# A change to a kernel

A Trainium2 kernel in raw Bass. Each change is traced through the code before it is run; then its result is given, and at the end why.

## The inputs

From the reference program:

~~~python
D_MODEL = 1024
BATCH = 1
SEQ = 512
DEPTH = 2
N_A = DEPTH // 2
N_B = DEPTH - N_A
POOL_WINDOWS = (2, 4, 8, 16)
POOL_GROUPS = len(POOL_WINDOWS)
GROUP_W = D_MODEL // POOL_GROUPS
MLA_HEADS = 8
QK_NOPE = 128
QK_ROPE = 64
V_HEAD = 128
Q_RANK = 768
KV_RANK = 256
ROPE_THETA = 10000.0
ATTN_SCALE = 1.0 / math.sqrt(QK_NOPE + QK_ROPE)
Q_BLOCK = 128
PEER_HEADS = 8
N_KEYS = 128
N_EXPERTS = N_KEYS * N_KEYS
PEER_TOPK = 16
PEER_DQ = 256
PEER_DHALF = PEER_DQ // 2
TOKEN_CHUNK = 128
PLE_DIM = 256
EPS = 1e-6
kernel_name = 'yoco_pool_mla_peer_ple_trunk'
_drawn_inputs = setup_inputs
def setup_inputs(seed: int = 0) -> dict:
    key = jax.random.key(seed)
    ks = jax.random.split(key, 24)
    f32 = jnp.float32
    def nrm(k, shape, fan_in):
        return jax.random.normal(k, shape, f32) * (fan_in ** -0.5)
    def gain(k, shape):
        return 1.0 + 0.02 * jax.random.normal(k, shape, f32)
    D = D_MODEL
    return {
        'x': jax.random.normal(ks[0], (BATCH, SEQ, D), f32),
        'p': jax.random.normal(ks[1], (DEPTH, BATCH, SEQ, PLE_DIM), f32),
        'positions': jax.random.randint(ks[2], (BATCH, 1), 0, 1024, jnp.int32) + jnp.arange(SEQ, dtype=jnp.int32)[None, :],
        'mix_norm': gain(ks[3], (DEPTH, D)),
        'ffn_norm': gain(ks[4], (DEPTH, D)),
        'pool_w': nrm(ks[5], (N_A, POOL_GROUPS, GROUP_W, GROUP_W), GROUP_W),
        'pool_scale': gain(ks[6], (N_A, D)),
        'kv_in_norm': gain(ks[7], (D,)),
        'w_dkv': nrm(ks[8], (D, KV_RANK + QK_ROPE), D),
        'kv_norm': gain(ks[9], (KV_RANK,)),
        'w_ukv': nrm(ks[10], (KV_RANK, MLA_HEADS * (QK_NOPE + V_HEAD)), KV_RANK),
        'w_dq': nrm(ks[11], (N_B, D, Q_RANK), D),
        'q_norm': gain(ks[12], (N_B, Q_RANK)),
        'w_uq': nrm(ks[13], (N_B, Q_RANK, MLA_HEADS * (QK_NOPE + QK_ROPE)), Q_RANK),
        'w_o': nrm(ks[14], (N_B, MLA_HEADS * V_HEAD, D), MLA_HEADS * V_HEAD),
        'peer_wq': nrm(ks[15], (DEPTH, D, PEER_HEADS * PEER_DQ), D),
        'peer_keys': nrm(ks[16], (DEPTH, PEER_HEADS, 2, N_KEYS, PEER_DHALF), PEER_DHALF),
        'peer_u': nrm(ks[17], (DEPTH, N_EXPERTS, D), D),
        'peer_v': nrm(ks[18], (DEPTH, N_EXPERTS, D), PEER_HEADS),
        'ple_norm': gain(ks[19], (DEPTH, D)),
        'ple_wg': nrm(ks[20], (DEPTH, D, D), D),
        'ple_wp': nrm(ks[21], (DEPTH, PLE_DIM, D), PLE_DIM),
        'final_norm': gain(ks[22], (D,)),
    }
def setup_inputs(seed=0):
    import zlib
    import numpy as np
    out = dict(_drawn_inputs(seed))
    spreads = {}
    factors = {'kv_in_norm': 8.0, 'kv_norm': 7.98, 'q_norm': 8.0, 'ple_norm': 7.437, 'final_norm': 2.819}
    for name, (base, spread) in spreads.items():
        noise = np.random.default_rng([zlib.crc32(name.encode()), seed]).standard_normal(out[name].shape)
        drawn = base * np.exp(spread * noise) if base else spread * noise
        out[name] = __import__('jax').numpy.asarray(drawn.astype(out[name].dtype))
    for name, factor in factors.items():
        out[name] = (out[name] * factor).astype(out[name].dtype)
    return out
~~~

## The kernel

This version passes the check below. Parts that the changes do not touch are left out, as marked.

~~~python
import numpy as np
import concourse.bass as bass
from concourse import mybir
from contextlib import ExitStack
F32 = mybir.dt.float32
BF16 = mybir.dt.bfloat16
I32 = mybir.dt.int32
U32 = mybir.dt.uint32
ALU = mybir.AluOpType
ACT = mybir.ActivationFunctionType
AX = mybir.AxisListType.X
P = 128
S, D, DEPTH = 512, 1024, 2
NC = S // P
DB = D // P
PAIRS = DEPTH * NC
WINDOWS = (2, 4, 8, 16)
GW = D // len(WINDOWS)
H, NOPE, ROPE, VH = 8, 128, 64, 128
HEAD_PAIRS = H // 2
HALF = ROPE // 2
QR, KVR = 768, 256
SCALE = 1.0 / float(np.sqrt(NOPE + ROPE))
PH, TOPK = 8, 16
KSEL = PH * TOPK
NEXP = P * P
PLE = 256
EPS = 1e-6
LOW = -3.0e38
RING = 2
PIECE = 2048
GROUP = 2
SLOTS = 9
DIAGS = 7
GATHERS = PAIRS * KSEL
LATE = 12
NEAR = 3 * D // 2
RANKED = 2
# ... lines 39 to 44 stand in the diff
FULL_ROWS, SHORT = 4, 4
FULL = FULL_ROWS * TOPK
CANDS = FULL + (TOPK - FULL_ROWS) * SHORT
G_KV, G_MIX1, G_PLE, G_CKV, G_Q = 0, DB, 2 * DB, 4 * DB, 4 * DB + KVR // P
G_MIX0 = G_Q + QR // P
G_FFN0 = G_MIX0 + DB
G_WIDTH = G_FFN0 + DB
# ... lines 52 to 67 left out
PLACED = [
# ... lines 69 to 146 left out
def incs(stage, g0, n):
    second = 1 if n == 2 else 0
    return {
        "pool": dict(normed=n, t_filled=n, t_copied=n, x_ready=n, pooled=n - 1, b_copied=0 if g0 else 1),
        "fnorm": dict(normed=n, hp_ready=n, t_filled=n if g0 else 2, t_copied=n if g0 else 2, gain_spread=1),
        **{name: dict(idx_ready=1) for name in RANKS},
        "latent": dict(normed=2 * n, hat_ready=n, t_filled=n + 1, t_copied=n + 1, m_copied=1, b_copied=1),
        "keys": dict(m_copied=2, b_copied=2),
        "dq": dict(normed=n, m_copied=1, b_copied=1, t_filled=n, t_copied=n),
        "uq": dict(m_copied=1, b_copied=1),
        "uqp": dict(m_copied=1, b_copied=1, t_filled=n, t_copied=n),
        "heads": dict(m_copied=2),
        "wo": dict(x_ready=n),
        "residual": dict(x_ready=1),
        "enorm": dict(normed=n, hat_ready=n, t_filled=n, t_copied=n),
# ... lines 162 to 168 stand in the diff
    }.get(stage, {})
def totals():
    count, at = {}, {}
    for st in SCHEDULE:
        at[st[:2]] = dict(count)
        for name, n in incs(*st).items():
            count[name] = count.get(name, 0) + n
    return at, count
AT, TOTAL = totals()
EMBED_GROUPS = [g0 for s, g0, n in SCHEDULE if s == "add"]
KEY_GROUPS = [g0 for i, (s, g0, n) in enumerate(SCHEDULE) if s == "asks0" and (g0 == 0 or any(
# ... lines 180 to 184 left out
def before(name, stage, g0):
    return AT[stage, g0].get(name, 0)
# ... lines 187 to 200 left out
    for (name, g0, i), n in PIECES.items():
        kept = [groups for kept_name, groups in KEPT if name == kept_name and g0 in groups and i < 4]
        held = HELD.get((name, i), ((), None, None))
        if kept or g0 in held[0]:
# ... lines 205 to 220 left out
def placed_parts(g):
    placed = [[] for _ in range(KSEL)]
    for name, g0, n, units in PLACED[g][0]:
        st = name, g0, n
        first = PARTS[st] - len(units)
        for i, unit in enumerate(units):
            placed[unit].append((st, first + i))
# ... lines 228 to 234 stand in the diff
def adds_on_dve(n):
    return DVE_DONE[n + 1]
def adds_on_pe(n):
    return n + 1 - DVE_DONE[n + 1]
def dots_and_adds():
    dots, adds, done, late = [], {}, 0, []
# ... lines 241 to 246 left out
    for n in range(GATHERS):
# ... lines 248 to 261 left out
def added_by(n):
    return ADDS[max(m for m in DVE_ADDED if m <= n)]
def run_between(stages, gather, close_pair=None):
    running, spread = {}, []
    def step():
        if spread:
            (stage, g0, n), part = spread[0]
            ended = next(running[stage, g0, n], "ended")
            if ended != STEP:
                assert part < PARTS[stage, g0, n] - 1 or ended == "ended", (stage, part)
                spread.clear()
# ... lines 273 to 277 left out
        stage, g0, n = st
# ... lines 279 to 299 left out
def trunk(nc, consts, pools, gcols, gains, positions, x, pT, uv, near, far, weights, keys, out):
    ctx = ExitStack()
    with ctx:
        def sb(name, shape, dt=F32):
            return ctx.enter_context(nc.sbuf_tensor(name, shape, dt))
        def sem(name):
            return ctx.enter_context(nc.semaphore(name))
        W2 = GROUP * P
        X = sb("X", [P, NC, D])
# ... lines 309 to 320 left out
        HP = sb("HP", [P, D])
        A = sb("A", [P, 2, D])
        TT = sb("TT", [P, DB, W2])
        TU = sb("TU", [P, DB, W2])
        SC = sb("SC", [P, PIECE])
# ... lines 326 to 332 left out
        slot = [sb(f"slot{i}", [P, 2 * D]) for i in range(SLOTS)]
        places = {"ring": ring, "slot": slot, "extra": extra, "KV": [KV[:, i * PIECE:(i + 1) * PIECE] for i in range(4)],
                  "KT": [KT[:, :, 2 * P:4 * P]]}
        diag = [sb(f"diag{i}", [P, P]) for i in range(DIAGS)]
# ... lines 337 to 340 left out
        gate = sb("gate", [P, RANKED, KSEL])
# ... lines 342 to 346 left out
        half_f = sb("half_f", [P, 2, KSEL])
        shifted = sb("shifted", [P, PH, TOPK])
        gsum = sb("gsum", [P, PH])
        grec = sb("grec", [P, PH])
        amax = sb("amax", [P, NC * H])
        nmax = sb("nmax", [P, NC * H])
        asum = sb("asum", [P, NC * H])
# ... lines 354 to 362 stand in the diff
        inv = cst[:, C_INV:C_INV + HALF]
        eps = cst[:, C_EPS:C_EPS + 1]
        def ps(name, width):
            return ctx.enter_context(nc.psum_tensor(name, [P, width], F32))
        acc = ps("acc", D)
        M = ps("M", D)
        T = ps("T", D)
        B = ps("B", D)
        MB = (M, B)
        blocks = "p (b t) -> p b t"
        sq_out = A[:, 1, D // 2:D].bitcast(BF16)
# ... lines 374 to 392 left out
        cst_loaded, cols_loaded = sem("cst_loaded"), sem("cols_loaded")
        rows_of_gains_loaded, scale_spread = sem("rows_of_gains_loaded"), sem("scale_spread")
        pools_loaded, positions_loaded, one_ready = sem("pools_loaded"), sem("positions_loaded"), sem("one_ready")
        zeros_ready, pe_warmed = sem("zeros_ready"), sem("pe_warmed")
        later_pools_loaded = sem("later_pools_loaded")
        half_pooled, half_ready = sem("half_pooled"), sem("half_ready")
        x_loaded = [sem(f"x_loaded{c}") for c in range(NC)]
        w_loaded = {"ring": [sem(f"ring_loaded{i}") for i in range(RING)],
                    "KV": [sem(f"kept_loaded{i}") for i in range(4)], "KT": [sem("held_loaded")],
                    "extra": [sem(f"extra_loaded{i}") for i in range(3)],
                    "slot": [sem(f"slot_loaded{i}") for i in range(SLOTS)]}
        keys_loaded = sem("keys_loaded")
        pt_loaded = sem("pt_loaded")
        gain_spread = sem("gain_spread")
        weights_used, last_embedded = sem("weights_used"), sem("last_embedded")
        normed = sem("normed")
        hat_ready, hp_ready, x_ready = sem("hat_ready"), sem("hp_ready"), sem("x_ready")
        t_filled = sem("t_filled")
        t_copied, m_copied, b_copied = sem("t_copied"), sem("m_copied"), sem("b_copied")
        squared, mixed, pooled = sem("squared"), sem("mixed"), sem("pooled")
        att_scored, att_maxed, att_exped = sem("att_scored"), sem("att_maxed"), sem("att_exped")
        att_normed, att_turned, att_copied, att_out = (sem("att_normed"), sem("att_turned"),
                                                       sem("att_copied"), sem("att_out"))
        gate_shifted, gate_exped = sem("gate_shifted"), sem("gate_exped")
        idx_ready, gate_ready = sem("idx_ready"), sem("gate_ready")
        rows_loaded = [sem(f"rows_loaded{i}") for i in range(SLOTS)]
        dotted_or_added, gelued, weighted = sem("dotted_or_added"), sem("gelued"), sem("weighted")
        diag_ready, pe_added = sem("diag_ready"), sem("pe_added")
        out_ready, out_stored = sem("out_ready"), sem("out_stored")
# ... lines 422 to 427 stand in the diff
        late_rows = ([ring[i // 4][:, 512 * (i % 4):512 * (i % 4) + 512] for i in range(4 * RING)] +
                     [SC[:, 512 * i:512 * i + 512] for i in range(4)])
        late_loaded = [sem(f"late_loaded{i}") for i in range(LATE)]
        def weight_of(n):
            late = n - (GATHERS - LATE)
            return best[:, 0, late:late + 1] if late >= 0 else w[:, n % SLOTS:n % SLOTS + 1]
        def used(name, g0, i):
            return PIECES[name, g0, i] + 1
        def norm_number(stage, g0, i=0):
            return before("normed", stage, g0) + i
        block = ctx.enter_context(nc.Block())
        @block.sync
        def _(sp):
            sp.dma_start(X[:, 0, :], x[0:P, :]).then_inc(x_loaded[0], 16)
# ... lines 442 to 446 left out
            for (name, g0, i), n in PIECES.items():
                if name == "ple_wp":
                    width, c = GROUP * P, g0 % NC
                    if groups:
                        sp.wait_ge(weights_used, last_wp)
                    if g0 < PAIRS - GROUP:
                        normed_by = "fnorm", g0 + GROUP
                        sp.wait_ge(t_filled, before("t_filled", *normed_by) + GROUP)
# ... lines 455 to 457 left out
                if had is not None and not there:
                    sp.wait_ge(weights_used, had + 1)
# ... lines 460 to 473 left out
                if n == FIRST_PIECES - 1:
                    sp.dma_start(KV[:, 4 * P:12 * P], pools[:, 4 * P:12 * P]).then_inc(later_pools_loaded, 16)
                    sp.dma_start(pos_i[:], positions).then_inc(positions_loaded, 16)
                    for c in range(1, NC):
                        sp.dma_start(X[:, c, :], x[c * P:(c + 1) * P, :]).then_inc(x_loaded[c], 16)
# ... lines 479 to 481 left out
        def _(pool):
            nc.gpsimd.memset(diag[0][:], 0.0).then_inc(zeros_ready, 1)
            nc.gpsimd.memset(rooted[:, :], 1.0).then_inc(one_ready, 1)
            for g in range(PAIRS):
                for k in range(KSEL):
                    if k in ranks_of(g):
                        pool.wait_ge(idx_ready, before("idx_ready", ranks_of(g)[k], g) + 1)
                    n, s = g * KSEL + k, (g * KSEL + k) % SLOTS
                    if n < SLOTS:
                        if s >= FIRST_SLOT:
                            pool.wait_ge(weights_used, s - FIRST_SLOT + 2)
                    elif on_dve(n - SLOTS):
                        pool.wait_ge(dotted_or_added, ADDS[n - SLOTS])
                    else:
                        pool.wait_ge(pe_added, adds_on_pe(n - SLOTS))
                    width = 2 * D if n < GATHERS - LATE else NEAR
                    nc.gpsimd.indirect_dma_start(
                        out=slot[s][:, 0:width], out_offset=None, in_=uv[g // NC] if n < GATHERS - LATE else near,
                        in_offset=bass.IndirectOffsetOnAxis(ap=idx[:, g % RANKED, k:k + 1], axis=0),
# ... lines 501 to 507 stand in the diff
                    in_offset=bass.IndirectOffsetOnAxis(ap=idx[:, (PAIRS - 1) % RANKED, k:k + 1], axis=0),
                ).then_inc(late_loaded[i], 16)
        @block.tensor
        def _(pe):
            def piece(name, g0, i):
                where, h, loads, _, _ = HOMES[PIECES[name, g0, i]]
                pe.wait_ge(w_loaded[where][h], 16 * (loads + 1))
                return places[where][h]
            def transposes(src, n, width=P, at=0):
                for b in range(n):
                    last = nc.tensor.transpose(T[0:width, at + b * P:at + (b + 1) * P],
                                               src[:, b * width:(b + 1) * width], ident)
                return last
# ... lines 521 to 526 left out
            def products(g0, n, name, pieces, lhsT, kb, cols, at=lambda i: i * 256):
                for i in pieces:
# ... lines 529 to 533 left out
                    last.then_inc(weights_used, 1)
# ... lines 535 to 538 left out
            def warm(times, dst=M, by=diag[0][:]):
                for _ in range(times):
                    last = nc.tensor.matmul(dst[:, 0:P], by, by, start=True, stop=True)
                return last
            def spread(dst, row):
                for half in range(2):
                    at = ROWS + 2 * row + half
# ... lines 546 to 549 left out
            def gain_stage(g, n):
                pe.wait_ge(m_copied, before("m_copied", "gain", g))
                spread(M, 3).then_inc(gain_spread, 1)
                yield
            def renorm_stage(g, n):
                pe.wait_ge(t_copied, before("t_copied", "renorm", g))
                spread(T, 1 + g // NC).then_inc(gain_spread, 1)
                yield
                yield
                pe.wait_ge(hp_ready, before("hp_ready", "renorm", g) + 1)
            def pool_stage(g0, n):
                if g0 == 0:
# ... lines 562 to 566 left out
                    spread(acc, 1).then_inc(gain_spread, 1)
                yield
                for i in range(n):
# ... lines 570 to 583 left out
                    last.then_inc(t_filled, 1)
# ... lines 585 to 601 left out
                    last.then_inc(pooled if i < n - 1 else weights_used, 1)
            def fnorm_stage(g0, n):
                if g0 == 0:
# ... lines 605 to 607 left out
                    for half in range(2):
                        pe.wait_ge((half_ready, x_ready)[half], 1)
                        transposes(X[:, 0, half * 512:half * 512 + 512], 4, at=half * 512).then_inc(t_filled, 1)
# ... lines 611 to 615 left out
                spread(M, 1 + g0 // NC).then_inc(gain_spread, 1)
# ... lines 617 to 621 left out
            def asks_stage(half, g0, n):
                stage, width = f"asks{half}", n * P
                lo = place_of(g0) * P
# ... lines 625 to 641 left out
                def scores(p):
# ... lines 643 to 648 left out
                    for i in range(n):
                        for e in range(2):
                            at = (p % 2) * 512 + (2 * i + e) * P
# ... lines 652 to 664 left out
            def latent_stage(g0, n):
                t0 = before("t_copied", "latent", g0)
# ... lines 667 to 705 left out
            def dq_stage(g0, n):
# ... lines 707 to 710 left out
                for i in range(n):
# ... lines 712 to 714 left out
                    transposes(A[:, i, :], QR // P).then_inc(t_filled, 1)
            def uq_stage(g0, n):
                pe.wait_ge(t_copied, before("t_copied", "uq", g0))
                wait_mb("uq", g0)
                for q in range(4):
                    wp = piece("w_uq_nope", g0, q)
                    for e in range(2):
                        if e:
                            yield STEP
                        at = (2 * (q % 2) + e) * W2
# ... lines 725 to 728 left out
                    last.then_inc(weights_used, 1)
                    yield
            def uqp_stage(g0, n):
# ... lines 732 to 735 left out
                for i in range(n):
# ... lines 737 to 739 left out
                    transposes(qpe[i], H, ROPE).then_inc(t_filled, 1)
# ... lines 741 to 789 left out
            def enorm_stage(g0, n):
                for i in range(n):
# ... lines 792 to 794 left out
                    transposes(A[:, i, :], DB).then_inc(t_filled, 1)
            def gates_stage(g0, n):
                pe.wait_ge(t_copied, before("t_copied", "gates", g0))
                wait_mb("gates", g0, n)
                for i in range(4):
# ... lines 800 to 804 left out
                    last.then_inc(weights_used, 1)
                    yield
            def half_product(ch, i, wp):
                half, k0 = i // 2, 4 * (i % 2)
                for k in range(4):
                    last = nc.tensor.matmul(MB[ch][:, half * 512:half * 512 + 512],
                                            TT[:, k0 + k, ch * P:(ch + 1) * P], wp[:, k * 512:k * 512 + 512],
                                            start=(k0 + k == 0), stop=(k0 + k == DB - 1))
                return last
            def wp_stage(g0, n):
                pe.wait_ge(b_copied, before("b_copied", "wp", g0))
                wp = piece("ple_wp", g0 - 1, 0)
                for half in range(2):
                    if half:
                        yield STEP
                    last = product(B[:, half * 512:half * 512 + 512], pt, 1, wp[:, half * 1024:half * 1024 + 1024],
                                   2, 512)
                last.then_inc(last_embedded, 1)
                yield
# ... lines 824 to 837 stand in the diff
                wait_mb("add", g0, n)
                wp = piece("ple_wp", g0, 0)
                for i in range(n):
                    if i:
                        yield STEP
                    for half in range(2):
                        last = product(MB[i][:, half * 512:half * 512 + 512], pt, i,
                                       wp[:, half * 1024:half * 1024 + 1024], 2, 512)
                last.then_inc(weights_used, 1)
                yield
            stages = dict(pool=pool_stage, fnorm=fnorm_stage, asks0=lambda g, n: asks_stage(0, g, n),
# ... lines 849 to 851 left out
                          gain=gain_stage, renorm=renorm_stage)
            def gather(n):
                if on_dve(n):
                    return
                g, k = divmod(n, KSEL)
                mine = [m for m in range(g * KSEL, (g + 1) * KSEL) if not on_dve(m)]
                if n == mine[0] and g:
                    pe.wait_ge(x_ready, before("x_ready", "residual", g - 1) + 1)
                s = n % SLOTS
                pe.wait_ge(diag_ready, adds_on_pe(n))
                whole = [m for m in mine if m < GATHERS - LATE]
                for half in range(2 if n in whole else 1):
# ... lines 864 to 870 stand in the diff
                if n >= GATHERS - WARM_LAST:
                    warm(2, M, ident)
            run_between(stages, gather)
        @block.scalar
        def _(act):
            def norms(stage, g0, srcs, width, i=0):
                n = norm_number(stage, g0, i)
                for j, src in enumerate(srcs):
# ... lines 879 to 881 left out
                    nc.scalar.activation(sq_out[:, 0:width], src, ACT.Square, accum_out=ss[:, n + j:n + j + 1]
# ... lines 883 to 886 left out
                nc.scalar.activation(rms[:, n:n + len(srcs)], ss[:, n:n + len(srcs)], ACT.Sqrt, bias=eps,
                                     scale=1.0 / width).then_inc(normed, len(srcs))
# ... lines 889 to 895 left out
            def gain_stage(g, n):
                yield
                act.wait_ge(gain_spread, before("gain_spread", "gain", g) + 1)
                act.wait_ge(weights_used, used("ple_wg", 2, 2))
                nc.scalar.activation(final_gain, M[:, :], ACT.Copy).then_inc(m_copied, 1)
            def fnorm_stage(g0, n):
# ... lines 902 to 906 left out
                for i in range(n):
                    yield
                    act.wait_ge(t_filled, before("t_filled", "fnorm", g0) + i + 1)
                    lo = place_of(g0 + i) * P
                    nc.scalar.activation(TT[:, :, lo:lo + P], T[:, :].rearrange(blocks, t=P), ACT.Copy
                                         ).then_inc(t_copied, 1)
            def asks_stage(half, g0, n):
                stage = f"asks{half}"
                for p in range(4):
                    yield
                    act.wait_ge(weights_used, used("wq", g0, 4 * half + p))
                    if p >= 2:
                        act.wait_ge(t_filled, before("t_filled", stage, g0) + p - 1)
                    nc.scalar.activation(asked[:, p % 2, :, 0:n * P],
                                         (B, M)[p % 2][:, :].rearrange("p (e t) -> p e t", e=2)[:, :, 0:n * P],
                                         ACT.Copy).then_inc((b_copied, m_copied)[p % 2], 1)
# ... lines 923 to 926 left out
            def rank_stage(name, g, n):
# ... lines 928 to 931 left out
                if g == 0:
                    r = norm_number("fnorm", 0)
                    act.wait_ge(hp_ready, 1)
# ... lines 935 to 938 left out
            def latent_stage(g0, n):
# ... lines 940 to 943 left out
                act.wait_ge(weights_used, used("w_dkv", g0, 0))
                yield from norms("latent", g0, [MB[i][:, 0:KVR] for i in range(n)], KVR, n)
            def keys_stage(g0, n):
                c = g0 % NC
                yield
                act.wait_ge(weights_used, used("w_ukv_k", g0, 0))
                for i in range(2):
                    nc.scalar.activation(KT[:, 4 * i:4 * i + 4, c * P:(c + 2) * P], MB[i][:, :].rearrange(blocks, t=W2),
                                         ACT.Copy).then_inc(copied[i], 1)
                yield
                act.wait_ge(weights_used, used("w_ukv_v", g0, 0))
                for i in range(n):
                    nc.scalar.activation(V[:, c + i, :], MB[i][:, :], ACT.Copy).then_inc(copied[i], 1)
            def dq_stage(g0, n):
                for _ in range(3):
                    yield
                act.wait_ge(weights_used, used("w_dq", g0, 2))
                yield from norms("dq", g0, [MB[i][:, 0:QR] for i in range(n)], QR)
            def uq_stage(g0, n):
                for half in range(2):
                    yield
                    yield
                    act.wait_ge(weights_used, used("w_uq_nope", g0, 2 * half + 1))
                    nc.scalar.activation(QT[:, 4 * half:4 * half + 4, :], MB[half][:, :].rearrange(blocks, t=W2),
                                         ACT.Copy).then_inc(copied[half], 1)
            def uqp_stage(g0, n):
                for _ in range(3):
                    yield
                for i in range(n):
                    yield
                    act.wait_ge(t_filled, before("t_filled", "uqp", g0) + i + 1)
                    nc.scalar.activation(QPT[:, :, i * P:(i + 1) * P], T[0:ROPE, :].rearrange(blocks, t=P), ACT.Copy
                                         ).then_inc(t_copied, 1)
            def heads_stage(g, n):
# ... lines 978 to 980 left out
                at = (g % GROUP) * P
                def copy(k):
# ... lines 983 to 985 left out
                    nc.scalar.activation(probT[:, :, 0:width], T[:, :].rearrange("p (e s) -> p e s", e=2)[:, :, 0:width],
                                         ACT.Copy).then_inc(att_copied, 1)
                def exp(k):
                    act.wait_ge(att_maxed, pair0 + k + 1)
                    for e in range(2):
                        n = c * H + 2 * k + e
                        nc.scalar.activation(prob[:, k % 2, e, 0:width], B[:, e * 512:e * 512 + width], ACT.Exp,
                                             bias=nmax[:, n:n + 1], scale=SCALE, accum_out=asum[:, n:n + 1]
# ... lines 994 to 1011 left out
            def gates_stage(g0, n):
                for _ in range(4):
                    yield
                act.wait_ge(weights_used, used("ple_wg", g0, 3))
                for i in range(n):
                    nc.scalar.activation(A[:, i, :], MB[i][:, :], ACT.Sigmoid).then_inc(copied[i], 1)
# ... lines 1018 to 1025 left out
                        c = (g0 + i) % NC
                        act.wait_ge(out_ready, c + 1)
                        act.dma_start(out[c * P:(c + 1) * P, :], outs[c]).then_inc(out_stored, 16)
            def tail_stage(g0, n):
                c = g0 % NC
                act.wait_ge(half_summed, 2)
# ... lines 1032 to 1051 stand in the diff
                yield
            stages = dict(pool=pool_stage, fnorm=fnorm_stage, asks0=lambda g, n: asks_stage(0, g, n),
                          asks1=lambda g, n: asks_stage(1, g, n), trig=trig_stage,
                          rank0=lambda g, n: rank_stage("rank0", g, n), rank1=lambda g, n: rank_stage("rank1", g, n),
                          rank_a=lambda g, n: rank_stage("rank_a", g, n), rank_b=lambda g, n: rank_stage("rank_b", g, n),
                          rank_c=lambda g, n: rank_stage("rank_c", g, n),
                          rank_d=lambda g, n: rank_stage("rank_d", g, n),
                          rank_e=lambda g, n: rank_stage("rank_e", g, n),
                          latent=latent_stage, keys=keys_stage, dq=dq_stage, uq=uq_stage, uqp=uqp_stage,
                          heads=heads_stage, enorm=enorm_stage, gates=gates_stage, add=add_stage, tail=tail_stage,
                          gain=gain_stage)
            def gather(n):
                g, k = divmod(n, KSEL)
# ... lines 1065 to 1070 stand in the diff
                nc.scalar.activation(weight_of(n), act_a[:, s:s + 1], ACT.Copy, scale=gate[:, g % RANKED, k:k + 1]
                                     ).then_inc(weighted, 1)
                if not on_dve(n):
                    if adds_on_pe(n) == DIAGS:
                        act.wait_ge(pe_warmed, 1)
                    act.wait_ge(weighted, n + 1)
                    if not slot_frees_diag(n) and adds_on_pe(n) > DIAGS:
                        act.wait_ge(pe_added, adds_on_pe(n) - DIAGS)
                    nc.scalar.activation(diag[adds_on_pe(n) % DIAGS][:], ident, ACT.Copy, scale=weight_of(n)
                                         ).then_inc(diag_ready, 1)
            act.wait_ge(scale_spread, 1)
            nc.scalar.activation(pool_scale, B[:, :], ACT.Copy).then_inc(b_copied, 1)
# ... lines 1083 to 1087 left out
        def _(dve):
            steps = [0]
            def step(ins):
                ins.then_inc(dve_steps, 1)
                steps[0] += 1
            def settle():
                dve.wait_ge(dve_steps, steps[0])
            def reciprocal_rms(stage, g0, i=0):
                n = norm_number(stage, g0, i)
                dve.wait_ge(normed, n + 1)
# ... lines 1098 to 1100 left out
            def columns(at, n):
                return gc[:, at:at + n].unsqueeze(2).broadcast_to([P, n, P])
            def pool_stage(g0, n):
                def mix(i):
                    g = g0 + i
                    r = reciprocal_rms("pool", g0, i)
                    if g >= 2:
                        dve.wait_ge(t_filled, before("t_filled", "pool", g0) + i)
                    nc.vector.tensor_scalar(hpool[:, g % 2, :], X[:, g, :], r, None, ALU.mult).then_inc(mixed, 1)
                def turned(i):
                    if g0 + i == 0:
                        dve.wait_ge(cols_loaded, 16)
                    dve.wait_ge(t_filled, before("t_filled", "pool", g0) + i + 1)
                    nc.vector.tensor_tensor(
                        TP.rearrange("p a (b t) -> p a b t", t=P), T[:, :].rearrange("p (a b t) -> p a b t", a=2, t=P),
                        gc[:, G_MIX0:G_MIX0 + DB].rearrange("p (a b) -> p a b", a=2).unsqueeze(3)
                        .broadcast_to([P, 2, DB // 2, P]), ALU.mult).then_inc(t_copied, 1)
                def product_done(i):
                    if i < n - 1:
                        dve.wait_ge(pooled, before("pooled", "pool", g0) + i + 1)
                    else:
                        dve.wait_ge(weights_used, used("pool_w", g0, 0))
                def add_first():
                    dve.wait_ge(b_copied, 1)
                    for half in range(2):
                        at = slice(half * 512, half * 512 + 512)
# ... lines 1127 to 1158 left out
            def fnorm_stage(g0, n):
                yield
                if g0 == 0:
                    for half in range(2):
                        dve.wait_ge(t_filled, before("t_filled", "fnorm", 0) + half + 1)
                        nc.vector.tensor_tensor(TT[:, 4 * half:4 * half + 4, 0:P],
                                                T[:, half * 512:half * 512 + 512].rearrange(blocks, t=P),
                                                columns(G_FFN0 + 4 * half, 4), ALU.mult).then_inc(t_copied, 1)
                for i in range(n):
# ... lines 1168 to 1173 left out
                    nc.vector.scalar_tensor_tensor(HN[i] if g else HP[:, :], X[:, g % NC, :], r, (M if g else acc)[:, :],
                                                   ALU.mult, ALU.mult).then_inc(hp_ready, 1)
# ... lines 1176 to 1319 left out
            def rope(dst, src, heads, c, tmp):
# ... lines 1321 to 1327 left out
                lo, hi = slice(0, HALF), slice(HALF, ROPE)
# ... lines 1329 to 1335 left out
            def latent_stage(g0, n):
                c, t0 = g0 % NC, before("t_filled", "latent", g0)
# ... lines 1338 to 1343 left out
                for i in range(n):
                    yield
                    dve.wait_ge(t_filled, t0 + i + 1)
                    at = slice(i * P, (i + 1) * P)
# ... lines 1348 to 1369 left out
            def dq_stage(g0, n):
                for _ in range(4):
                    yield
                for i in range(n):
# ... lines 1374 to 1376 left out
                    nc.vector.tensor_scalar(A[:, i, 0:QR], MB[i][:, 0:QR], r, None, ALU.mult).then_inc(copied[i], 1)
                nb = QR // P
                for i in range(n):
                    yield
                    dve.wait_ge(t_filled, before("t_filled", "dq", g0) + i + 1)
                    nc.vector.tensor_tensor(TT[:, 0:nb, i * P:(i + 1) * P], T[:, 0:QR].rearrange(blocks, t=P),
                                            columns(G_Q, nb), ALU.mult).then_inc(t_copied, 1)
            def uqp_stage(g0, n):
                yield
                yield
                dve.wait_ge(weights_used, used("w_uq_pe", g0, 1))
# ... lines 1388 to 1423 left out
            def wo_stage(g0, n):
                for _ in range(4):
                    yield
                dve.wait_ge(weights_used, used("w_o", g0, 3))
                for i in range(n):
                    c = (g0 + i) % NC
                    nc.vector.tensor_tensor(X[:, c, :], X[:, c, :], MB[i][:, :], ALU.add).then_inc(x_ready, 1)
                    if i < n - 1:
                        yield STEP
            def residual_stage(g, n):
                dve.wait_ge(pe_added, adds_on_pe((g + 1) * KSEL - 1))
                dve.wait_ge(dotted_or_added, added_by((g + 1) * KSEL - 1))
                nc.vector.tensor_tensor(X[:, g % NC, :], X[:, g % NC, :], acc[:, :], ALU.add).then_inc(x_ready, 1)
                yield
            def enorm_stage(g0, n):
                yield
                for i in range(n):
# ... lines 1441 to 1443 left out
                    nc.vector.tensor_scalar(A[:, i, :], X[:, (g0 + i) % NC, :], r, None, ALU.mult).then_inc(hat_ready, 1)
                for i in range(n):
                    yield
                    dve.wait_ge(t_filled, before("t_filled", "enorm", g0) + i + 1)
                    nc.vector.tensor_tensor(TT[:, :, i * P:(i + 1) * P], T[:, :].rearrange(blocks, t=P),
                                            columns(G_PLE + (g0 // NC) * DB, DB), ALU.mult).then_inc(t_copied, 1)
            def add_stage(g0, n):
                yield
                dve.wait_ge(weights_used, used("ple_wp", g0, 0))
                for i in range(n):
                    name = ("m_copied", "b_copied")[i]
                    dve.wait_ge(copied[i], before(name, "add", g0))
                    nc.vector.tensor_tensor(A[:, i, :], A[:, i, :], MB[i][:, :], ALU.mult).then_inc(copied[i], 1)
                    yield STEP
                for i in range(n):
                    c, name = (g0 + i) % NC, ("m_copied", "b_copied")[i]
                    dve.wait_ge(copied[i], before(name, "add", g0) + 1)
                    nc.vector.tensor_tensor(X[:, c, :], X[:, c, :], A[:, i, :], ALU.add).then_inc(x_ready, 1)
                    if i < n - 1:
                        yield STEP
                if g0 >= NC:
                    yield
                    yield
                    if g0 == NC:
                        dve.wait_ge(m_copied, before("m_copied", "gain", PAIRS - 1) + 1)
                    for i in range(n):
                        c = (g0 + i) % NC
                        r = reciprocal_rms("add", g0, i)
                        nc.vector.scalar_tensor_tensor(outs[c], X[:, c, :], r, final_gain, ALU.mult, ALU.mult
                                                       ).then_inc(out_ready, 1)
            def tail_stage(g0, n):
                c = g0 % NC
                halves = [slice(half * 512, half * 512 + 512) for half in range(2)]
                def add_far(i):
                    n = GATHERS - LATE + i
                    dve.wait_ge(late_loaded[i], 16)
                    dve.wait_ge(weighted, n + 1)
# ... lines 1481 to 1517 stand in the diff
                settle()
                for at in halves:
                    nc.vector.tensor_scalar(outs[c][:, at], outs[c][:, at], out_rstd[:, 0:1], None, ALU.mult
                                            ).then_inc(out_ready, 1)
                yield
            stages = dict(pool=pool_stage, fnorm=fnorm_stage, asks0=lambda g, n: asks_stage(0, g, n),
# ... lines 1524 to 1531 left out
                          renorm=renorm_stage)
            late = []
            def add_late():
                while late:
                    n = late.pop()
                    g, k = divmod(n, KSEL)
                    s, Xc = n % SLOTS, X[:, g % NC, :]
                    dve.wait_ge(weighted, n + 1)
                    if n - 1 in ADDS and ADDS[n - 1] > DOTS[n]:
                        dve.wait_ge(dotted_or_added, ADDS[n - 1])
                    nc.vector.scalar_tensor_tensor(Xc, slot[s][:, D:2 * D], w[:, s:s + 1], Xc,
                                                   ALU.mult, ALU.add).then_inc(dotted_or_added, 1)
            def gather(n):
                g, k = divmod(n, KSEL)
# ... lines 1546 to 1557 stand in the diff
                    late.append(n)
            def close_pair(g):
                add_late()
            dve.wait_ge(cst_loaded, 16)
            step(nc.vector.tensor_scalar(place[:], iota, float(P), None, ALU.mult))
            settle()
# ... lines 1564 to 1593 left out
     w_o, peer_wq, peer_keys, peer_u, peer_v, ple_norm, ple_wg, ple_wp, final_norm) = (
# ... lines 1595 to 1643 left out
~~~

## The check

Each version is built for the chip and then run in the instruction-level simulator with its race detector on. The run must end, and the outputs must be finite and agree with the reference within bounds. A version can fail by a data race, a semaphore race, a deadlock, NaN or inf, wrong values, a read of memory that it has not written, or a refusal by the build. The simulator fills memory that was never written with NaN and refuses most reads of bytes that still belong to an earlier tile. The race detector takes semaphore waits and drains, with what follows from them, as order. Queue order serves between TensorE's matmuls and transposes, except in the row-tile case below; on another engine it does not order a compute instruction's write after an earlier compute instruction's read, whatever the distance. It also counts as data races, when nothing orders them, two engines on one PSUM bank and 32-partition quadrant, reads included; two matmuls from different row tiles of one tiling mode into one bank and quadrant; and two Pool instructions in which different Q7 cores both read or both write the same 16 partitions, the cores being counted from each operand's start partition. A wait on an engine's compute instruction covers its earlier compute instructions. Most reads of SBUF or PSUM bytes last written under another tensor's name are refused, padding included.

## Change 1, to the kernel above

~~~diff
--- before.py
+++ after.py
@@ -39,6 +39,10 @@
 DESCRIPTORS = 2048
 ROWS = 64
 WARM, WARM_AGAIN, WARM_LAST = 11, 3, 5
+FAR_ON_PE = (5, 6)
+FAR_ORDER = FAR_ON_PE + tuple(i for i in range(LATE) if i not in FAR_ON_PE)
+HP_MOVES = GATHERS - KSEL + 40
+TAIL_COLUMNS = ((0, 512), (512, 768), (768, 1024))
 STEP = "step"
 C_IDENT, C_MASK, C_IOTA, C_INV, C_EPS = 0, P, 2 * P, 2 * P + TOPK, 2 * P + TOPK + HALF
 C_WIDTH = C_EPS + 1
@@ -162,7 +166,7 @@
         "gates": dict(m_copied=1, b_copied=second),
         "add": dict(m_copied=1, b_copied=second, x_ready=n, normed=n if g0 >= NC else 0),
         "renorm": dict(hp_ready=1, gain_spread=1),
-        "tail": dict(normed=1, t_filled=2, t_copied=2),
+        "tail": dict(normed=1, t_filled=4, t_copied=4),
         "gain": dict(m_copied=1, gain_spread=1),
         "asks0": dict(b_copied=2, m_copied=2, t_filled=4, t_copied=4),
         "asks1": dict(b_copied=2, m_copied=2, t_filled=4, t_copied=4),
@@ -228,7 +232,7 @@
     return placed
 def on_dve(n):
     g, k = divmod(n, KSEL)
-    return n < GATHERS - LATE and PLACED[g][1][k] == "D"
+    return n == GATHERS - 1 or (n < GATHERS - LATE and PLACED[g][1][k] == "D")
 DVE_DONE = [0]
 for _n in range(GATHERS):
     DVE_DONE.append(DVE_DONE[-1] + on_dve(_n))
@@ -354,9 +358,9 @@
         arec = sb("arec", [P, NC * H])
         pos_i = sb("pos_i", [P, NC], I32)
         pos_f = sb("pos_f", [P, NC])
-        single = sb("single", [P, 7])
-        out_ss, out_rms = single[:, 0:2], single[:, 2:4]
-        rooted, out_bias, out_rstd = single[:, 4:5], single[:, 5:6], single[:, 6:7]
+        single = sb("single", [P, 9])
+        out_ss, out_rms = single[:, 0:3], single[:, 3:5]
+        rooted, out_bias, out_rstd = single[:, 5:6], single[:, 6:8], single[:, 8:9]
         ident = cst[:, C_IDENT:C_IDENT + P]
         mask = cst[:, C_MASK:C_MASK + P]
         iota = cst[:, C_IOTA:C_IOTA + TOPK]
@@ -422,6 +426,7 @@
         dve_steps = sem("dve_steps")
         half_summed, hat_scaled, half_gated, half_added = (sem("half_summed"), sem("hat_scaled"), sem("half_gated"),
                                                            sem("half_added"))
+        hp_moved, columns_multiplied = sem("hp_moved"), sem("columns_multiplied")
         out_squared, out_biased, out_rooted = sem("out_squared"), sem("out_biased"), sem("out_rooted")
         trig_shifted, trig_done = sem("trig_shifted"), sem("trig_done")
         copied = (m_copied, b_copied)
@@ -501,7 +506,7 @@
                     ).then_inc(rows_loaded[s], 16)
             pool.wait_ge(weights_used, used("ple_wp", PAIRS - 2, 0))
             pool.wait_ge(last_embedded, 1)
-            for i in range(LATE):
+            for i in FAR_ORDER:
                 k = KSEL - LATE + i
                 nc.gpsimd.indirect_dma_start(
                     out=late_rows[i], out_offset=None, in_=far,
@@ -824,14 +829,34 @@
             def tail_stage(g0, n):
                 t0 = before("t_copied", "tail", g0)
                 pe.wait_ge(t_copied, t0)
+                for i in FAR_ON_PE:
+                    pe.wait_ge(late_loaded[i], 16)
+                    nc.tensor.matmul(acc[:, 512:D], diag[adds_on_pe(GATHERS - LATE + i) % DIAGS][:], late_rows[i],
+                                     start=False, stop=(i == FAR_ON_PE[-1])).then_inc(pe_added, 1)
+                wg = [piece("ple_wg", g0, i) for i in range(4)]
+                def gated(k, lo, hi):
+                    at = (k % 4) * 512 + lo % 512
+                    return nc.tensor.matmul(M[:, lo:hi], TT[:, k, 0:P], wg[2 * (lo // 512) + k // 4][:, at:at + hi - lo],
+                                            start=(k == 0), stop=(k == DB - 1))
                 for half in range(2):
                     pe.wait_ge(half_summed, half + 1)
-                    transposes(X[:, g0 % NC, half * 512:half * 512 + 512], 4, at=half * 512).then_inc(t_filled, 1)
+                    for quarter in (2 * half, 2 * half + 1):
+                        at = quarter * GW
+                        transposes(X[:, g0 % NC, at:at + GW], 2, at=at).then_inc(t_filled, 1)
                     if half == 0:
-                        warm(5, M, ident)
-                    pe.wait_ge(t_copied, t0 + half + 1)
-                    for i in (half, half + 2):
-                        half_product(0, i, piece("ple_wg", g0, i)).then_inc(weights_used, 1)
+                        warm(2, M, ident)
+                        for quarter in range(2):
+                            pe.wait_ge(t_copied, t0 + quarter + 1)
+                            for lo in (0, 512):
+                                for k in (2 * quarter, 2 * quarter + 1):
+                                    gated(k, lo, lo + 512)
+                    else:
+                        for lo, hi in TAIL_COLUMNS:
+                            for k in range(4, DB):
+                                if lo == 0 and k % 2 == 0:
+                                    pe.wait_ge(t_copied, t0 + k // 2 + 1)
+                                last = gated(k, lo, hi)
+                            last.then_inc(columns_multiplied, 1)
                 yield
             def add_stage(g0, n):
                 pe.wait_ge(pt_loaded, 16 * (EMBED_GROUPS.index(g0) + 1))
@@ -864,7 +889,8 @@
                     last = nc.tensor.matmul(acc[:, half * 512:half * 512 + 512],
                                             diag[adds_on_pe(n) % DIAGS][:],
                                             slot[s][:, D + half * 512:D + half * 512 + 512],
-                                            start=(n == mine[0]), stop=(n == (whole if half else mine)[-1]))
+                                            start=(n == mine[0]),
+                                            stop=(n == (whole if half else mine)[-1] and not (half and g == PAIRS - 1)))
                 last.then_inc(pe_added, 1)
                 if n == GATHERS - WARM_LAST:
                     wait_mb("tail", PAIRS - 1, 1)
@@ -1032,20 +1058,20 @@
                 yield from norms("tail", g0, rows(g0, 1), D)
                 nc.scalar.activation(out_rms[:, 0:1], ident[:, 0:1], ACT.Sigmoid)
                 act.wait_ge(hat_scaled, 1)
-                for half in range(2):
-                    at = slice(half * 512, half * 512 + 512)
-                    act.wait_ge(weights_used, used("ple_wg", g0, 2 + half))
-                    nc.scalar.activation(A[:, 0, at], M[:, at], ACT.Sigmoid,
+                for j, (lo, hi) in enumerate(TAIL_COLUMNS):
+                    act.wait_ge(columns_multiplied, j + 1)
+                    nc.scalar.activation(A[:, 0, lo:hi], M[:, lo:hi], ACT.Sigmoid,
                                          scale=rstd[:, norm_number("tail", g0):norm_number("tail", g0) + 1]
                                          ).then_inc(half_gated, 1)
-                    if half:
-                        nc.scalar.activation(out_rms[:, 0:1], out_ss[:, 0:1], ACT.Sqrt)
-                    act.wait_ge(half_added, half + 1)
-                    nc.scalar.activation(sq_out[:, at], X[:, c, at], ACT.Square, accum_out=out_ss[:, half:half + 1]
-                                         ).then_inc(out_squared, 1)
-                    act.wait_ge(out_squared, half + 1)
-                act.wait_ge(out_biased, 1)
-                nc.scalar.activation(out_rms[:, 1:2], out_ss[:, 1:2], ACT.Sqrt, bias=out_bias[:, 0:1], scale=1.0 / D
+                    if j < 2:
+                        act.wait_ge(half_added, j + 1)
+                        nc.scalar.activation(sq_out[:, lo:hi], X[:, c, lo:hi], ACT.Square, accum_out=out_ss[:, j:j + 1]
+                                             ).then_inc(out_squared, 1)
+                act.wait_ge(out_squared, 2)
+                nc.scalar.activation(out_rms[:, 0:1], out_ss[:, 0:1], ACT.Sqrt)
+                act.wait_ge(out_squared, 3)
+                act.wait_ge(out_biased, 2)
+                nc.scalar.activation(out_rms[:, 1:2], out_ss[:, 2:3], ACT.Sqrt, bias=out_bias[:, 1:2], scale=1.0 / D
                                      ).then_inc(out_rooted, 1)
                 act.wait_ge(out_ready, NC)
                 act.dma_start(out[c * P:(c + 1) * P, 0:D // 2], outs[c][:, 0:D // 2]).then_inc(out_stored, 16)
@@ -1065,6 +1091,10 @@
                 s = n % SLOTS
                 if k in ranks_of(g):
                     act.wait_ge(gate_ready, before("idx_ready", ranks_of(g)[k], g) + 1)
+                if n == HP_MOVES:
+                    act.wait_ge(t_copied, before("t_copied", "tail", g))
+                    act.wait_ge(hp_ready, before("hp_ready", "renorm", g) + 1)
+                    nc.scalar.activation(T[:, :], HP[:, :], ACT.Copy).then_inc(hp_moved, 1)
                 act.wait_ge(dotted_or_added, DOTS[n])
                 nc.scalar.activation(act_a[:, s:s + 1], a[:, s:s + 1], ACT.Gelu_apprx_tanh).then_inc(gelued, 1)
                 act.wait_ge(gelued, n + 1)
@@ -1481,37 +1511,51 @@
                     settle()
                     return nc.vector.scalar_tensor_tensor(X[:, c, halves[1]], late_rows[i], weight_of(n),
                                                           X[:, c, halves[1]], ALU.mult, ALU.add)
-                for i in range(2):
-                    step(add_far(i))
+                near_half, far_half = halves
                 dve.wait_ge(pe_added, adds_on_pe(GATHERS - 1))
-                nc.vector.tensor_tensor(X[:, c, halves[0]], X[:, c, halves[0]], acc[:, halves[0]], ALU.add
-                                        ).then_inc(half_summed, 1)
-                for i in range(2, 4):
-                    step(add_far(i))
-                for half in range(2):
-                    dve.wait_ge(t_filled, before("t_filled", "tail", g0) + half + 1)
-                    nc.vector.tensor_tensor(TT[:, 4 * half:4 * half + 4, 0:P],
-                                            T[:, half * 512:half * 512 + 512].rearrange(blocks, t=P),
-                                            columns(G_PLE + DB + 4 * half, 4), ALU.mult).then_inc(t_copied, 1)
-                    if half == 0:
-                        for i in range(4, LATE - 1):
+                dve.wait_ge(dotted_or_added, added_by(GATHERS - 1))
+                step(nc.vector.tensor_tensor(X[:, c, near_half], X[:, c, near_half], acc[:, near_half], ALU.add))
+                dve.wait_ge(weighted, GATHERS)
+                settle()
+                s = (GATHERS - 1) % SLOTS
+                nc.vector.scalar_tensor_tensor(X[:, c, near_half], slot[s][:, D:D + 512], weight_of(GATHERS - 1),
+                                               X[:, c, near_half], ALU.mult, ALU.add).then_inc(half_summed, 1)
+                for quarter in range(4):
+                    if quarter == 2:
+                        dve.wait_ge(pe_added, adds_on_pe(GATHERS - 1) + len(FAR_ON_PE))
+                        step(nc.vector.tensor_tensor(X[:, c, far_half], X[:, c, far_half], acc[:, far_half], ALU.add))
+                        for i in FAR_ORDER[len(FAR_ON_PE):-1]:
                             step(add_far(i))
-                        add_far(LATE - 1).then_inc(half_summed, 1)
+                        add_far(FAR_ORDER[-1]).then_inc(half_summed, 1)
+                    dve.wait_ge(t_filled, before("t_filled", "tail", g0) + quarter + 1)
+                    nc.vector.tensor_tensor(TT[:, 2 * quarter:2 * quarter + 2, 0:P],
+                                            T[:, quarter * GW:quarter * GW + GW].rearrange(blocks, t=P),
+                                            columns(G_PLE + DB + 2 * quarter, 2), ALU.mult).then_inc(t_copied, 1)
                 m = norm_number("tail", g0)
                 dve.wait_ge(normed, m + 1)
                 nc.vector.reciprocal(rstd[:, m:m + 1], rms[:, m:m + 1]).then_inc(hat_scaled, 1)
                 dve.wait_ge(half_summed, 2)
                 dve.wait_ge(last_embedded, 1)
-                for half, at in enumerate(halves):
-                    dve.wait_ge(half_gated, half + 1)
+                for j, (lo, hi) in enumerate(TAIL_COLUMNS):
+                    at = slice(lo, hi)
+                    dve.wait_ge(half_gated, j + 1)
                     step(nc.vector.tensor_tensor(A[:, 0, at], A[:, 0, at], B[:, at], ALU.mult))
                     settle()
                     nc.vector.tensor_tensor(X[:, c, at], X[:, c, at], A[:, 0, at], ALU.add).then_inc(half_added, 1)
-                    dve.wait_ge(half_added, half + 1)
+                    dve.wait_ge(half_added, j + 1)
+                    if j == 2:
+                        nc.vector.tensor_tensor_reduce(
+                            out=SC[:, at], in0=X[:, c, at], in1=X[:, c, at], scale=1.0, scalar=0.0,
+                            op0=ALU.mult, op1=ALU.add, accum_out=out_ss[:, 2:3]).then_inc(out_squared, 1)
                     step(nc.vector.tensor_tensor(outs[c][:, at], X[:, c, at], final_gain[:, at], ALU.mult))
-                    if half == 0:
+                    if j == 0:
                         dve.wait_ge(out_squared, 1)
-                        nc.vector.tensor_scalar(out_bias[:, :], out_ss[:, 0:1], 1.0 / D, EPS, ALU.mult, ALU.add
+                        nc.vector.tensor_scalar(out_bias[:, 0:1], out_ss[:, 0:1], 1.0 / D, EPS, ALU.mult, ALU.add
+                                                ).then_inc(out_biased, 1)
+                    if j == 1:
+                        dve.wait_ge(out_squared, 2)
+                        dve.wait_ge(out_biased, 1)
+                        nc.vector.tensor_scalar(out_bias[:, 1:2], out_ss[:, 1:2], 1.0 / D, out_bias[:, 0:1], ALU.mult, ALU.add
                                                 ).then_inc(out_biased, 1)
                 dve.wait_ge(out_rooted, 1)
                 step(nc.vector.reciprocal(out_rstd[:, :], out_rms[:, 1:2]))
@@ -1546,12 +1590,11 @@
                 s = n % SLOTS
                 if n == GATHERS - 1:
                     add_late()
-                    dve.wait_ge(pe_added, adds_on_pe(GATHERS - LATE - 1))
-                    dve.wait_ge(dotted_or_added, added_by(GATHERS - 1))
-                    step(nc.vector.tensor_tensor(X[:, g % NC, 512:D], X[:, g % NC, 512:D], acc[:, 512:D], ALU.add))
+                if n == HP_MOVES + SLOTS:
+                    dve.wait_ge(hp_moved, 1)
                 dve.wait_ge(rows_loaded[s], 16 * (n // SLOTS + 1))
                 nc.vector.tensor_tensor_reduce(
-                    out=slot[s][:, 0:D], in0=slot[s][:, 0:D], in1=HP[:, :], scale=1.0, scalar=0.0,
+                    out=slot[s][:, 0:D], in0=slot[s][:, 0:D], in1=(HP if n < HP_MOVES + SLOTS else T)[:, :], scale=1.0, scalar=0.0,
                     op0=ALU.mult, op1=ALU.add, accum_out=a[:, s:s + 1]).then_inc(dotted_or_added, 1)
                 add_late()
                 if on_dve(n) and n < GATHERS - 1:
~~~

### Trace

1. Hunks in order.
 - Constants: `FAR_ON_PE = (5, 6)`, `FAR_ORDER`, `HP_MOVES`, `TAIL_COLUMNS`.
 - `incs`: tail `t_filled` and `t_copied` go from 2 to 4.
 - `on_dve`: gather 1023 becomes a DVE add.
 - `single`: 7 to 9 columns, re-sliced.
 - New semaphores `hp_moved`, `columns_multiplied`.
 - Pool: the far gathers are issued in `FAR_ORDER`.
 - PE tail: two far matmuls into `acc[:, 512:D]`, transposes per 256-column quarter of `T`, gate products into `M` in three column ranges.
 - PE gather: the `stop` flag of the last pair's upper half.
 - ACT tail: three sigmoids, two squares, changed square root inputs.
 - ACT gather: copies `HP` into `T`.
 - DVE tail: near half, quarters, three column ranges, a square sum into `SC`.
 - DVE gather: dots read `T` from `HP_MOVES + SLOTS`; the acc add before the last dot is removed.

2. Constants. GATHERS = 8 * 128 = 1024, so HP_MOVES = 1024 - 128 + 40 = 936, and dots read `T` from n = 945. FAR_ORDER = 5, 6, 0, 1, 2, 3, 4, 7, 8, 9, 10, 11. Each `late_loaded[i]` is its own semaphore, so the issue order does not disturb any wait.

3. `single`: `out_ss` 0:3, `out_rms` 3:5, `rooted` 5:6, `out_bias` 6:8, `out_rstd` 8:9. These are disjoint and end at 9. `rooted` is set by `memset(rooted[:, :], 1.0)`. This closes.

4. Gather 1023. Does anything still expect a PE add? `gather` on PE returns for `on_dve(n)`, and ACT builds no diag. The DVE tail adds `slot[s][:, D:D + 512]` with `weight_of(1023)` = `best[:, 0, 11:12]` after `weighted` reaches 1024; NEAR = 1536 covers those columns. `mine[-1]` becomes 1022 at most. Whether `ADDS` counts an increment for 1023 depends on `dots_and_adds`, whose loop is left out. The tail add increments `half_summed` and not `dotted_or_added`, so `added_by(GATHERS - 1)` rests on those unseen lines. Nothing printed decides it.

5. Far matmuls. For i = 5 and 6 the gathers are 1017 and 1018. With A adds by PE in all, the last being 1022, their numbers are A - 5 and A - 4. Seven diags hold A - 6 to A, so neither has been overwritten. The rows are waited on by `late_loaded[i]`. `start=False` adds to the bank's sum, and DVE reads the upper half only after `adds_on_pe(GATHERS - 1) + len(FAR_ON_PE)`. The near-half read concerns the other bank of `acc`, since a bank holds 512 fp32 columns. This closes.

6. HP move. ACT waits for `t_copied` before the tail and for `hp_ready`, then writes `T`; DVE waits `hp_moved` at n = 945. The dot then has one PSUM input, `T`, and one SBUF input, the slot, which the Trainium skill's PSUM page allows (two PSUM inputs would not be). PE writes `T` again only after `half_summed` 1, which follows all DVE dots. Whether every stage raising `t_copied` precedes gather 936 on ACT depends on `PLACED`, which is left out.

7. PE tail quarters. `T` has 1024 fp32 columns per partition, two banks: columns 0:512 and 512:1024. For half 0 the loop takes quarters 0 and 1:
 `transposes(X[:, g0 % NC, at:at + GW], 2, at=at).then_inc(t_filled, 1)`
 With GW = 256, quarter 0 writes `T[:, 0:256]` and raises `t_filled` to base + 1. Quarter 1 writes `T[:, 256:512]`, the same bank and all four quadrants, and raises it to base + 2. Between the two there is no wait on PE.
 DVE, quarter 0: `dve.wait_ge(t_filled, before("t_filled", "tail", g0) + quarter + 1)`, which is base + 1, then reads `T[:, 0:256]`.
 Is there an order between that read and quarter 1's transposes? DVE needs only base + 1, which says nothing of quarter 1. PE's first wait on `t_copied` in this half, `t0 + quarter + 1`, comes after both quarters have been issued and after `warm(2, M, ident)`. So nothing orders a TensorE write and a VectorE read of one bank.
 The PSUM page of the Trainium skill makes this a collision on bank and quadrant even when columns are disjoint. The check counts it as a data race.

8. Half 1 repeats it: quarters 2 and 3 write `T[:, 512:768]` and `T[:, 768:1024]` without a wait, and DVE reads the first at base + 3. The replaced code moved 512 columns, a whole bank, per `t_filled` step.

9. Gate products. The index `wg[2 * (lo // 512) + k // 4]` at `(k % 4) * 512 + lo % 512` matches the layout of `half_product`. k = 0 starts on 512 columns of each bank; k = 4 to 7 add on, so accumulation holds.
 Columns 512:768 and 768:1024 lie in one bank of `M`. PE raises `columns_multiplied` to 2 after the first range and goes straight on to write the second. ACT waits `columns_multiplied, j + 1` = 2 for j = 1 and reads `M[:, 512:768]`. PE waits on nothing from ACT there, since the `t_copied` wait is taken only for `lo == 0`. This is a second unordered pair on one bank, ScalarE reading against TensorE writing. For j = 0 the banks differ and it closes.

10. `out_squared`. ACT raises it at j = 0 and 1, DVE at j = 2. DVE waits for `out_squared` 2 inside j = 1, so its third increment cannot overtake, and ACT's waits for 2 and 3 each have one meaning. `out_ss[:, 2:3]` is read after 3, and `out_bias[:, 1:2]` after `out_biased` 2.

11. `SC[:, 768:1024]` overwrites half of `late_rows[9]`. Its reader is `add_far(9)` on DVE, before the increment to `half_summed` 2, on which DVE waits. A wait on an engine's compute instruction covers its earlier compute instructions, so this closes.

12. `weights_used` loses the tail's four increments. The printed waiter on them, in the ACT tail, is removed with them; another waiter could only stand in left-out lines.

13. Weighing. Two shared-bank races are certain from the printed lines: `T` quarters between PE and DVE, met first, and the last two ranges of `M` between PE and ACT. Neither depends on timing, as no semaphore chain orders either pair. The unseen schedule behind `ADDS` or `PLACED` could only bring an earlier hang, which nothing printed shows. The forecast is a data race, as a PSUM bank conflict on `T`.

Verdict before the run: it fails with a data race (chance of passing: 5 in 100).

### Result

The version failed with a data race.

~~~text
PsumBankConflict: PSUM bank conflict (core 0): DVE READ(T) and the earlier PE WRITE(T) both use PSUM bank 4, partitions 0-31, and nothing orders them: the earlier instruction is PE instruction #3404 and engine DVE is only synchronized with PE instructions through #3402.
Prior Instruction I-8968 :  PE Matmult out=[dt.float32@T_set+384:[[1024, 128], [1, 128]]] in=[dt.float32@cst_set:[[305, 128], [1, 128]], dt.float32@X_set+3456:[[4096, 128], [1, 128]]] start_tensor_calc=True stop_tensor_calc=True is_transpose=True tile_size=(128, 128) tile_position=(0, 0)  update:S[t_filled]++1
Current Instruction I-20842 : DVE TensorTensor wait:S[t_filled]>=71 out=[dt.float32@TT_set:[[2048, 128], [256, 2], [1, 128]]] in=[dt.float32@T_set:[[1024, 128], [1, 256]], dt.float32@gc_set+24:[[56, 128], [1, 2], [0, 128]]] op=AluOpType.mult  update:S[t_copied]++1
~~~

## Trying a fix

Step 7 found it: DVE's `t_filled` wait for 71 covers PE #3402, ending quarter 0; #3404 writes `T_set+384`, quarter 1, in bank 4. Step 8 repeats it, and step 9 is ACT's same slip on `M`. Each reader must await its bank's last writer, without stalling PE.

~~~diff
--- before.py
+++ after.py
@@ -1060,5 +1060,5 @@
                 act.wait_ge(hat_scaled, 1)
                 for j, (lo, hi) in enumerate(TAIL_COLUMNS):
-                    act.wait_ge(columns_multiplied, j + 1)
+                    act.wait_ge(columns_multiplied, (1, 3, 3)[j])
                     nc.scalar.activation(A[:, 0, lo:hi], M[:, lo:hi], ACT.Sigmoid,
                                          scale=rstd[:, norm_number("tail", g0):norm_number("tail", g0) + 1]
@@ -1528,5 +1528,5 @@
                             step(add_far(i))
                         add_far(FAR_ORDER[-1]).then_inc(half_summed, 1)
-                    dve.wait_ge(t_filled, before("t_filled", "tail", g0) + quarter + 1)
+                    dve.wait_ge(t_filled, before("t_filled", "tail", g0) + 2 * (quarter // 2) + 2)
                     nc.vector.tensor_tensor(TT[:, 2 * quarter:2 * quarter + 2, 0:P],
                                             T[:, quarter * GW:quarter * GW + GW].rearrange(blocks, t=P),
~~~

DVE now awaits base + 2 or base + 4, after both quarters of a bank, and ACT awaits count 3 before reading the upper bank of `M`. PE issues both quarters, and all three ranges, without needing the delayed readers, so no cycle arises. Totals stay four for `t_filled` and three for `columns_multiplied`. The remaining risk is a fault later in the tail that the first one hid, likely around left-out lines; it seems modest. Chance of passing: 85 in 100.

The patched version stopped with an error in the simulator.

~~~text
RuntimeError: I-8996: start=False matmul into M outside an open accumulation group in that PSUM bank (none started, already stopped, or the data belongs to another group): missing start=True?
~~~

### A second try, on top of the first

The `T` conflict of the first try is gone; another fault that it hid now shows. Counting from I-8968, the last transpose of quarter 1, and giving each PE wait one number, I-8996 is the k = 4 product of range (768, 1024). That bank's group began at k = 0 with `gated(k, 512, 1024)`, as `start=True`. Range (512, 768) then reached k = 7, where `stop=(k == DB - 1)` closed it for the whole bank. The change set this off by splitting the bank's last products in two while keeping a stop per range. A repair can leave the group open until `hi` is the bank's end. A new `start=True` would instead discard the sums of k = 0 to 3. The far matmuls into `acc` already stop only at the last one.

~~~diff
--- before.py
+++ after.py
@@ -838,5 +838,5 @@
                     at = (k % 4) * 512 + lo % 512
                     return nc.tensor.matmul(M[:, lo:hi], TT[:, k, 0:P], wg[2 * (lo // 512) + k // 4][:, at:at + hi - lo],
-                                            start=(k == 0), stop=(k == DB - 1))
+                                            start=(k == 0), stop=(k == DB - 1 and hi % 512 == 0))
                 for half in range(2):
                     pe.wait_ge(half_summed, half + 1)
~~~

Range (0, 512) still stops at its own k = 7, and the upper bank now stops only at k = 7 of (768, 1024), so every `start=False` product meets an open group. ACT's wait for count 3 means that it reads the upper bank after that stop. No count or space changes, and sums are unaltered. What remains is the unrun rest of the tail: the square sums, `out_bias` and the output steps, whose printed waits close. Chance of passing: 87 in 100.

The patched version passed the check.

The run confirms that both bank races and the group error are gone; the patched version was not run on a chip. The patch cures the races and gives up two overlaps: DVE's copy beside its bank's second transposes, and ACT's second sigmoid beside the third range. The first forecast's "all three ranges, without needing the delayed readers" is false: the first range waits for `t_copied` from DVE, whose read needs only transposes already issued.

## Why change 1 failed

The deciding rule, no two engines on one bank and quadrant without an order between them, is in the check and on the Trainium skill's PSUM page. The code before the change transposed a whole 512-column bank per `t_filled` increment and ACT read a bank of `M` only after the `weights_used` increment of that bank's last product, which protected both reads.

The second fault has its own rule, shown by the second run: for matmuls called as here, all on the same 128 partitions, the simulator refuses a `start=False` matmul where the bank's accumulation group has already been stopped, even if the columns differ. Before the change each bank of `M` had one range of gate products in the tail, so the only stop among them was on the last. On trn2 the PSUM page gives `last_mm` no observable effect, so a chip's sums did not depend on that flag. The second try therefore only meets the simulator's rule; what a chip needed is the first try's two waits.

A chip is exposed too: the PSUM page says that such accesses in the same cycle raise `PSUM_COLLISION` and mostly give readers wrong data, disjoint columns included. The overlap on a chip was not run.

The trace in hindsight. Steps 7 and 8 hold, and step 7 decided the first run. Step 9's race on `M` is real by the code, though no run reported it: the failing run stopped earlier, and the first try had already mended it. Step 9 concluded that "accumulation holds"; that is right for the sums, but it did not follow `stop` through the two ranges of one bank, where the second run failed. Steps 4, 6 and 12 left points to the unprinted `ADDS`, `PLACED` and `weights_used` waiters; the patched version keeps those lines and passes, so none of them fails the check. Step 13's remark that the unseen schedule could only bring a hang was a guess.

To carry over. When a PSUM handoff is split into pieces smaller than a 2 KiB bank with one increment each, check that the write of the next piece in that bank and quadrant is ordered against the consumer's read of the previous one: either the producer waits for the read, or the consumer waits for the bank's last write. Disjoint columns do not help. Where the pieces are products of one accumulation group, check too that only the group's last product in that bank carries the stop, as the simulator asks.
